# A change to a kernel

A Trainium2 kernel in Tile. Each change is traced through the code before it is run; then its result is given, and at the end why.

## The inputs

From the reference program:

~~~python
D_MODEL = 1024
BATCH = 1
SEQ = 512
DEPTH = 2
GRID_W = 64
CTX_LEN = 256
N_BRANCH = 3
N_MOD = 6
ATTN_HEADS = D_MODEL // 256
ATTN_HD = 64
ATTN_VD = 2 * ATTN_HD
ATTN_W = ATTN_HEADS * ATTN_VD
QBLOCK = 128
ROPE_BASE = 10000.0
ROPE_AXIS_DIM = ATTN_HD // 2
ROPE_FREQS = ROPE_AXIS_DIM // 2
LAMBDA_INIT_BASE = 0.8
LAMBDA_INIT_AMP = 0.6
LAMBDA_INIT_RATE = 0.3
POOL_WINDOWS = (2, 4, 8, 16)
POOL_GROUPS = len(POOL_WINDOWS)
POOL_W = D_MODEL // 2
POOL_GC = POOL_W // POOL_GROUPS
HYENA_W = D_MODEL // 2
HYENA_ORDER = 2
HYENA_SHORT = 3
HYENA_BANDS = 16
HYENA_EMB = 2 * HYENA_BANDS + 1
HYENA_FFN = 64
HYENA_FAST_DECAY = 0.3
HYENA_SLOW_DECAY = 1.5
HYENA_TARGET = 1e-2
FFN_HIDDEN = -(-(8 * D_MODEL) // (3 * 256)) * 256
Q0 = 0
K0 = Q0 + ATTN_W
V0 = K0 + ATTN_W
P0 = V0 + ATTN_W
H0 = P0 + POOL_W
G0 = H0 + (HYENA_ORDER + 1) * HYENA_W
IN_W = G0 + N_BRANCH * D_MODEL
EPS = 1e-6
kernel_name = 'hybrid_diffattn_pool_hyena_dit'
~~~

The reference program's inputs, by name, type and shape:

~~~text
x: float32 [1, 512, 1024]
c: float32 [1, 1024]
ctx: float32 [1, 256, 1024]
c_ctx: float32 [1024]
w_mod: float32 [2, 1024, 6144]
b_mod: float32 [2, 6144]
norm1_g: float32 [2, 1024]
norm2_g: float32 [2, 1024]
w_in: float32 [2, 1024, 6656]
lam_qk: float32 [2, 4, 64]
subln_g: float32 [2, 128]
w_attn_o: float32 [2, 512, 1024]
w_pool: float32 [2, 4, 128, 128]
pool_scale: float32 [2, 512]
w_pool_o: float32 [2, 512, 1024]
w_short: float32 [2, 3, 1536]
b_short: float32 [2, 1536]
hf_w1: float32 [2, 33, 64]
hf_b1: float32 [2, 64]
hf_freq1: float32 [2, 64]
hf_w2: float32 [2, 64, 64]
hf_b2: float32 [2, 64]
hf_freq2: float32 [2, 64]
hf_w3: float32 [2, 64, 2048]
hy_bias: float32 [2, 2, 512]
w_hy_o: float32 [2, 512, 1024]
w_out: float32 [2, 1024, 1024]
w_ffn_in: float32 [2, 1024, 5632]
w_ffn_out: float32 [2, 2816, 1024]
final_g: float32 [1024]
~~~

## The kernel

This version passes the check below. Parts that the changes do not touch are left out, as marked.

~~~python
import math
from contextlib import ExitStack
import numpy as np
import concourse.bass as bass
import concourse.tile as tile
from concourse import mybir
from concourse._compat import with_exitstack
F32 = mybir.dt.float32
F32R = mybir.dt.float32r
AF = mybir.ActivationFunctionType
ALU = mybir.AluOpType
AX = mybir.AxisListType
P = 128
D = 1024
L = 512
C = 256
T = L + C
KD = 8
FH = 22
HEADS = 4
EPS = 1e-6
WIN = (2, 4, 8, 16)
PADC = 8
MAGIC = 12582912.0
INV2PI = 0.15915494309189535
PI_LO = 3.1415925
# ... lines 27 to 30 left out
NCOL = 121
FFN_PARTS = ((6, 6, 5, 5), (8, 7, 7))
GF = (((1, 1, 0), (0, 1, 1)) * 3 + ((1, 1, 1), (1, 2, 2)), ((2, 1, 2), (2, 1, 2), (2, 1, 2), (2, 2, 2)))
GF0 = (2, 0)
def constants():
    f = np.float32
    c = {}
    c["ident"] = np.eye(P, dtype=f)
    w = 2.0 * np.pi * (np.arange(P) + 0.5) / 256.0
    s = np.arange(P)
    ang = s[:, None] * w[None, :]
    c["dft"] = np.stack([np.cos(ang), -np.sin(ang)], 1).astype(f)
    ang = w[:, None] * (s[None, :] + 128)
    c["idft"] = np.stack([np.cos(ang) / 128.0, -np.sin(ang) / 128.0], 1).astype(f)
    sg = np.where(s % 2 == 0, 1.0, -1.0)
# ... lines 46 to 63 left out
    for n, base in ((L, 0), (C, L)):
        t01 = np.linspace(0.0, 1.0, n, dtype=np.float64).astype(f)
        tr = np.arange(n, dtype=f)
        an = (f(2.0 * math.pi) * tr)[:, None] * bands[None, :] / f(n)
        zz = np.concatenate([t01[:, None], np.cos(an), np.sin(an)], -1).astype(f)
        ex = np.exp(-t01[:, None] * deltas[None, :]).astype(f)
        nb = n // P
        z[:, 0, base:base + n] = zz.T
# ... lines 72 to 74 left out
        for m in range(-nb, nb):
            if m >= 0:
                v = ex[128 * m:128 * (m + 1)]
            else:
                t = 128 * (-m) - np.arange(P)
                v = np.where((t < n)[:, None], ex[np.minimum(t, n - 1)], 0.0)
            i = m + nb
            dec[q0 + i // 2, :, i % 2, :] = v
# ... lines 83 to 86 left out
    for g, wd in enumerate(WIN):
        hf = wd // 2
        for i in range(hf):
            edge[g, 0, i] = wd / (i + hf)
            edge[g, 1, i] = wd / (2 * hf - i) if i else 1.0
    c["edge"] = np.broadcast_to(edge.reshape(1, 64), (P, 64)).copy()
    return c
def layouts(inp):
    d = {}
    x = np.concatenate([inp["x"][0], inp["ctx"][0]], 0)
    d["ht"] = np.ascontiguousarray(x.T).reshape(KD, P, T)
    d["cc"] = np.ascontiguousarray(np.stack([inp["c"][0], inp["c_ctx"]], -1).reshape(KD, P, 2).transpose(1, 0, 2))
    cols = np.empty((2, P, NCOL), np.float32)
    for l in range(2):
        for r, n in ((R_N1, "norm1_g"), (R_N2, "norm2_g"), (R_BM, "b_mod"), (R_SUB, "subln_g"),
                     (R_PS, "pool_scale"), (R_WS, "w_short"), (R_BS, "b_short")):
            v = inp[n][l].reshape(-1, P)
            cols[l, :, r:r + v.shape[0]] = v.T
        for i, n in enumerate(("hf_b1", "hf_freq1", "hf_b2", "hf_freq2")):
            cols[l, 0:64, R_HF + i] = inp[n][l]
            cols[l, 64:128, R_HF + i] = inp[n][l]
    d["cols"] = cols
    def tiles(w, n):
        k, m = w.shape[1] // P, w.shape[2] // n
        return np.ascontiguousarray(w.reshape(-1, k, P, m, n).transpose(0, 3, 2, 1, 4)).reshape(-1, m, P, k * n)
    d["w_mod_first"] = tiles(inp["w_mod"][0:1, :, 0:2 * D], P)
    d["w_in"] = tiles(inp["w_in"], P)
    d["w_out"] = tiles(inp["w_out"], P)
    d["w_ffn_in"] = tiles(inp["w_ffn_in"], P)
    d["w_ffn_out"] = tiles(inp["w_ffn_out"], P)
    for n in ("w_attn_o", "w_pool_o", "w_hy_o"):
        d[n] = tiles(inp[n], 2 * P)
    for n in ("w_mod", "lam_qk", "w_pool", "hf_w1", "hf_w2", "hf_w3", "hy_bias", "final_g"):
        d[n] = np.ascontiguousarray(inp[n])
    return d
@with_exitstack
def build(ctx: ExitStack, tc: tile.TileContext, io: dict, out: bass.AP, dbg=None):
    nc = tc.nc
    V, A, PE, SP, G = nc.vector, nc.scalar, nc.tensor, nc.sync, nc.gpsimd
    cst = ctx.enter_context(tc.tile_pool(name="cst", bufs=1))
    sm = ctx.enter_context(tc.tile_pool(name="sm", bufs=4))
    wp = ctx.enter_context(tc.tile_pool(name="wp", bufs=2))
    keep = ctx.enter_context(tc.tile_pool(name="keep", bufs=1))
    dr = ctx.enter_context(tc.tile_pool(name="dr", bufs=1, space=bass.MemoryType.DRAM))
    uid = [0]
    def nm(s):
        uid[0] += 1
        return f"{s}{uid[0]}"
    ph = {}
    def phase(name, **tags):
        st = ExitStack()
        ph["pool"] = st.enter_context(tc.tile_pool(name=name, bufs=1, reuse_waits="tile"))
        ph["tags"] = tags
        return st
    def PT(tag, n, shape, dt=F32):
        size, cnt = ph["tags"][tag]
        assert int(np.prod(shape[1:])) * 4 <= size, (tag, n, shape)
        return ph["pool"].tile(shape, dt, tag=tag, name=nm(n), bufs=cnt)
    def TA(n, dt=F32R, shape=None):
        return keep.tile(shape or [P, T], dt, tag="a", name=nm(n), bufs=16)
    def TH(n, dt=F32):
        return keep.tile([P, T], dt, tag="h", name=nm(n), bufs=8)
    def TP(n, dt=F32, shape=None):
        return PT("p", n, shape or [P, min(ph["tags"]["p"][0] // 4, T)], dt)
    def TB(n, dt=F32, shape=None):
        return PT("b", n, shape or [P, 512], dt)
    def FB(tag, n, dt=F32, shape=None):
        return PT(tag if tag in ph["tags"] else "b", n, shape or [P, 512], dt)
    def SM(n, w, bufs=4):
        return sm.tile([P, w], F32, tag=f"sm{w}x{bufs}", name=nm(n), bufs=bufs)
    def CT(n, shape, dt=F32):
        return cst.tile(shape, dt, tag=n, name=n)
    ps = {}
    def open_psum(layer):
        st = ExitStack()
        ps["pool"] = st.enter_context(tc.tile_pool(name=f"ps{layer}", bufs=4, space=bass.MemoryType.PSUM))
        ps["layer"] = layer
        return st
    def PX(n="x"):
        return ps["pool"].tile([P, 512], F32, tag="x", name=nm(n), bufs=4)
    LAT, CTX = (0, L), (L, C)
    HALF = ((0, 256), (256, 256))
    class Acc:
        def __init__(self, rng):
            self.rng = rng
            if ps["layer"] == 0:
                t = ps["pool"].tile([P, 1024], F32, tag="d", name=nm("d"), bufs=2)
                self.aps = [t[:, c:c + n] for c, n in rng]
                end = rng[-1][0] + rng[-1][1]
                self.whole = [(t[:, rng[0][0]:end], rng[0][0], end - rng[0][0])]
            else:
                t = ps["pool"].tile([P, 512], F32, tag="d", name=nm("d"), bufs=4)
                self.aps = [t[:, c:c + n] if c < L else PX("dx")[:, 0:n] for c, n in rng]
                self.whole = [(a, c, n) for a, (c, n) in zip(self.aps, rng)]
        def segs(self):
            return [(a, c, n) for a, (c, n) in zip(self.aps, self.rng)]
        def pieces(self):
            return self.whole
    def split_to(hi, lo, src):
        A.copy(hi, src)
        V.tensor_tensor(out=lo, in0=src, in1=hi.bitcast(F32), op=ALU.subtract)
    def units(src, K, mts, xs, rng, evict):
        per = 2 if K <= 4 else 1
        def step(m):
            n = K * per * P
            raw = wp.tile([P, 1024], F32, tag="wr", name=nm("wr"), bufs=3)
            SP.dma_start(out=raw[:, 0:n], in_=src(m))
            wh = wp.tile([P, 1024], F32R, tag="wh", name=nm("wh"), bufs=2)
            wl = wp.tile([P, 1024], F32R, tag="wl", name=nm("wl"), bufs=2)
# ... lines 196 to 198 left out
            for j in range(per):
                acc = Acc(rng)
                for k in range(K):
                    for pi, (w, xi) in enumerate(((wh, 0), (wh, 1), (wl, 0))):
                        c0 = (k * per + j) * P
                        for o, c, nn in acc.segs():
                            PE.matmul(o, w[:, c0:c0 + P], x[k][xi][:, c:c + nn],
                                      start=(k == 0 and pi == 0), stop=(k == K - 1 and pi == 2))
                evict(m + j, acc)
        return [lambda m=m: step(m) for m in mts]
    def rstd(src, n, inv_n, name):
        t = SM(name + "t", n)
        V.tensor_scalar(out=t[:], in0=src, scalar1=inv_n, scalar2=EPS, op0=ALU.mult, op1=ALU.add)
        s = SM(name + "s", n)
        A.activation(s[:], t[:], AF.Sqrt)
        r = SM(name + "r", n)
        V.reciprocal(r[:], s[:])
        q = SM(name + "q", n)
        V.tensor_tensor(out=q[:], in0=r[:], in1=r[:], op=ALU.mult)
        V.tensor_tensor(out=q[:], in0=q[:], in1=t[:], op=ALU.mult)
        V.tensor_scalar(out=q[:], in0=q[:], scalar1=-0.5, scalar2=1.5, op0=ALU.mult, op1=ALU.add)
        r2 = SM(name + "z", n)
        V.tensor_tensor(out=r2[:], in0=r[:], in1=q[:], op=ALU.mult)
        return r2
    def spread(r, j0, n):
        dg = TB("dg")
        for j in range(n):
            V.tensor_scalar(out=dg[:, j * P:(j + 1) * P], in0=ident[:], scalar1=r[:, j0 + j:j0 + j + 1],
                            scalar2=None, op0=ALU.mult)
        o = PX("sp")
        PE.matmul(o[:, 0:n * P], ones[:], dg[:, 0:n * P], start=True, stop=True)
        return o[:, 0:n * P]
    def sumsq_add(st, hk, c0, n):
        cs = slice(c0, c0 + n)
        if c0 not in st:
            st[c0] = keep.tile([P, L], F32, tag="ssq", name=nm("ssq"), bufs=2)
            A.activation(st[c0][:, 0:n], hk[:, cs], AF.Square)
        else:
            sq = TB("sq")
            A.activation(sq[:, 0:n], hk[:, cs], AF.Square)
            V.tensor_tensor(out=st[c0][:, 0:n], in0=st[c0][:, 0:n], in1=sq[:, 0:n], op=ALU.add)
    def stats(src, n):
        o = PX("st")
        for j in range(n):
            PE.matmul(o[:, j:j + 1], src[:, j * P:(j + 1) * P], ones[:, 0:1], start=True, stop=True)
        return o[:, 0:n]
    def norm_range(hs, st, rng, g, sh, a):
        c0, n = rng
        s = 0 if c0 < L else 1
        r = rstd(stats(st[c0], n // P), n // P, 1.0 / D, "n")
        b = spread(r, 0, n // P)
        cs = slice(c0, c0 + n)
        for k in range(KD):
            if len(a) <= k:
                a.append((TA("ah"), TA("al")))
            hi, lo = a[k]
            t = TB("nt")
            V.scalar_tensor_tensor(out=t[:, 0:n], in0=hs[k][:, cs], scalar=g[s][:, k:k + 1], in1=b,
                                   op0=ALU.mult, op1=ALU.mult)
            A.activation(hi[:, cs], t[:, 0:n], AF.Identity, bias=sh[s][:, k:k + 1])
            V.scalar_tensor_tensor(out=lo[:, cs], in0=t[:, 0:n], scalar=sh[s][:, k:k + 1],
                                   in1=hi[:, cs].bitcast(F32), op0=ALU.add, op1=ALU.subtract)
    cols = [CT(f"cols{l}", [P, NCOL]) for l in range(2)]
    mods = [CT(f"mod{l}", [P, 48, 2]) for l in range(2)]
    cact = CT("cact", [P, 8, 2])
    def first_norm(hs):
        o = PX("mo")
        ov = o[:, 0:16].rearrange("p (m v) -> p m v", v=2)
        acc = [[TB("ma") for _ in range(2)] for _ in range(2)]
        st, sp = {}, {}
        for i in range(8):
            hv = [TA("wm", F32, [P, 512]) for _ in range(2)]
            for h in range(2):
                SP.dma_start(out=hv[h][:], in_=io["w_mod_first"][0, 8 + i, :, h * 512:(h + 1) * 512])
            if i < 4:
                t = PT("y", "wm", [P, 1024])
            elif i < 7:
                t = wp.tile([P, 1024], F32, tag="wr", name=nm("wr"), bufs=3)
            else:
                t = PT("u", "wm", [P, 1024])
            SP.dma_start(out=t[:], in_=io["w_mod"][0][i * P:(i + 1) * P, 0:1024])
            if i < 4:
                for k in (2 * i, 2 * i + 1):
                    SP.dma_start(out=hs[k][:], in_=io["ht"][k])
            for k in range(8):
                PE.matmul(ov[:, i, :], hv[k // 4][:, (k % 4) * P:(k % 4 + 1) * P], cact[:, k, :],
                          start=(k == 0), stop=(k == 7))
            for v in range(2):
                for h in range(2):
                    src = t[:, h * 512:(h + 1) * 512]
                    if i == 0:
                        V.tensor_scalar(out=acc[v][h][:], in0=src, scalar1=cact[:, i, v:v + 1], scalar2=None,
                                        op0=ALU.mult)
                    else:
                        V.scalar_tensor_tensor(out=acc[v][h][:], in0=src, scalar=cact[:, i, v:v + 1],
                                               in1=acc[v][h][:], op0=ALU.mult, op1=ALU.add)
            if i < 4:
                for k in (2 * i, 2 * i + 1):
                    for c0, n in (LAT, CTX):
                        sumsq_add(st, hs[k], c0, n)
            elif i == 4:
                for c0, n in (LAT, CTX):
                    r = rstd(stats(st[c0], n // P), n // P, 1.0 / D, "n")
                    sp[c0] = spread(r, 0, n // P)
            elif i < 7:
                c0, n = (LAT, CTX)[i - 5]
                for k in range(8):
                    V.tensor_tensor(out=hs[k][:, c0:c0 + n], in0=hs[k][:, c0:c0 + n], in1=sp[c0], op=ALU.mult)
        for v in range(2):
            for m in range(8):
                PE.matmul(o[:, 16 + v * 8 + m:17 + v * 8 + m], acc[v][m // 4][:, (m % 4) * P:(m % 4 + 1) * P],
                          ones[:, 0:1], start=True, stop=True)
        for v in range(2):
            V.tensor_tensor(out=mods[0][:, 8:16, v], in0=ov[:, :, v], in1=cols[0][:, R_BM + 8:R_BM + 16],
                            op=ALU.add)
            V.tensor_tensor(out=mods[0][:, 0:8, v], in0=o[:, 16 + v * 8:24 + v * 8],
                            in1=cols[0][:, R_BM:R_BM + 8], op=ALU.add)
        g, sh = norm_cols(0, 0, 2)
        a = []
        for k in range(8):
            hi, lo = TA("ah"), TA("al")
            for s, (c0, n) in enumerate((LAT, CTX)):
                cs = slice(c0, c0 + n)
                A.activation(hi[:, cs], hs[k][:, cs], AF.Identity, scale=g[s][:, k:k + 1], bias=sh[s][:, k:k + 1])
                V.tensor_scalar(out=hs[k][:, cs], in0=hs[k][:, cs], scalar1=g[s][:, k:k + 1],
                                scalar2=sh[s][:, k:k + 1], op0=ALU.mult, op1=ALU.add)
                V.tensor_tensor(out=lo[:, cs], in0=hs[k][:, cs], in1=hi[:, cs].bitcast(F32), op=ALU.subtract)
            a.append((hi, lo))
        return a
    def mod_steps(l, n, nv):
        for hf in range(2):
            acc = [FB("fl", "ma") for _ in range(nv)]
            for k in range(8):
                raw = FB("fx", "mr")
                SP.dma_start(out=raw[:], in_=io["w_mod"][l][k * P:(k + 1) * P,
                                                           n * 1024 + hf * 512:n * 1024 + (hf + 1) * 512])
                for v in range(nv):
                    sc = cact[:, k, v:v + 1]
                    if k == 0:
                        V.tensor_scalar(out=acc[v][:], in0=raw[:], scalar1=sc, scalar2=None, op0=ALU.mult)
                    else:
                        V.scalar_tensor_tensor(out=acc[v][:], in0=raw[:], scalar=sc, in1=acc[v][:],
                                               op0=ALU.mult, op1=ALU.add)
                if k < 7:
                    yield False, nv
            o = PX("mo")
            for v in range(nv):
                for m in range(4):
# ... lines 347 to 349 left out
            for v in range(nv):
                V.tensor_tensor(out=mods[l][:, m0:m0 + 4, v], in0=o[:, v * 4:v * 4 + 4],
                                in1=cols[l][:, R_BM + m0:R_BM + m0 + 4], op=ALU.add)
            yield True, nv
    background = []
    whole = [True]
    def step():
        while background:
            try:
                whole[0], cost = next(background[0])
                return cost
            except StopIteration:
                background.pop(0)
        return None
    def pump(n=1):
        while n > 0:
            c = step()
            if c is None:
                return
            n -= c
    def settle():
        while not whole[0]:
            step()
    def finish(n=0):
        while len(background) > n and step() is not None:
            pass
    def norm_cols(l, which, nv):
# ... lines 377 to 379 left out
        for v in range(nv):
            t = CT(nm(f"g{l}{which}{v}"), [P, 8])
            V.scalar_tensor_tensor(out=t[:], in0=mods[l][:, sc * 8:sc * 8 + 8, v], scalar=1.0,
                                   in1=cols[l][:, r:r + 8], op0=ALU.add, op1=ALU.mult)
            s = CT(nm(f"s{l}{which}{v}"), [P, 8])
            V.tensor_copy(s[:], mods[l][:, (sc - 1) * 8:sc * 8, v])
            g.append(t)
            sh.append(s)
        return g, sh
    HY0 = dict(fm=(3072, 4), mh=(3072, 2), b=(2048, 10), y=(4096, 4), w=(4096, 1), u=(6144, 2),
               kl=(14336, 1), kc=(6144, 1))
    HY1 = dict(fm=(2048, 4), b=(2048, 13), y=(4096, 4), u=(6144, 2), kl=(14336, 2))
    psum = open_psum(0)
    pst = phase("hyena0", **HY0)
    SP.dma_start(out=cact[:], in_=io["cc"])
    SP.dma_start(out=cols[0][:], in_=io["cols"][0])
    ident = CT("ident", [P, P])
    SP.dma_start(out=ident[:], in_=io["ident"])
    ones = CT("ones", [P, P])
    V.memset(ones[:], 1.0)
    A.activation(cact[:], cact[:], AF.Silu)
    dfth, dftl, idfth, idftl = (CT(n, [P, 2, P], F32R) for n in ("dfth", "dftl", "idfth", "idftl"))
    idft = CT("idft", [P, 2, P])
    sgn = CT("sgn", [P, 2])
    def transforms():
        dft = TB("dftraw")
        SP.dma_start(out=dft[:, 0:256], in_=io["dft"].rearrange("p r f -> p (r f)"))
        SP.dma_start(out=idft[:], in_=io["idft"])
        SP.dma_start(out=sgn[:], in_=io["sgn"])
        split_to(dfth[:].rearrange("p r f -> p (r f)"), dftl[:].rearrange("p r f -> p (r f)"), dft[:, 0:256])
        split_to(idfth[:], idftl[:], idft[:])
    def sin_of(dst, src, b, f):
        w = src.shape[1]
        x, t = FB("fx", "sx")[:, 0:w], FB("fx", "sn")[:, 0:w]
        V.tensor_scalar(out=x, in0=src, scalar1=b, scalar2=f, op0=ALU.add, op1=ALU.mult)
        V.tensor_scalar(out=t, in0=x, scalar1=INV2PI, scalar2=MAGIC, op0=ALU.mult, op1=ALU.add)
        V.tensor_scalar(out=t, in0=t, scalar1=-MAGIC, scalar2=None, op0=ALU.add)
        for cc in (C1, C2, C3):
            V.scalar_tensor_tensor(out=x, in0=t, scalar=-cc, in1=x, op0=ALU.mult, op1=ALU.add)
        V.tensor_scalar(out=x, in0=x, scalar1=PI_LO, scalar2=-PI_LO, op0=ALU.min, op1=ALU.max)
        A.activation(dst, x, AF.Sin)
    def mlp_steps(l, res):
        W = T if l == 0 else L
        rng = [LAT, CTX] if l == 0 else [LAT]
        z = [FB("fx", "z", F32, [P, W]) if l else PT("fm", "z", [P, W]) for _ in range(2)]
        for d in range(2):
            SP.dma_start(out=z[d][0:33, 0:W], in_=io["zt"][:, d, 0:W])
        w12 = FB("fx", "w12", shape=[P, 2, 64])
        SP.dma_start(out=w12[0:33, 0, :], in_=io["hf_w1"][l])
        SP.dma_start(out=w12[0:64, 1, :], in_=io["hf_w2"][l])
        SP.dma_start(out=w12[64:128, 1, :], in_=io["hf_w2"][l])
        w3 = PT("w", "w3", [P, 2, 512])
        for d in range(2):
            SP.dma_start(out=w3[64 * d:64 * d + 64].rearrange("p o c -> p (o c)"),
                         in_=io["hf_w3"][l][:, d * 1024:(d + 1) * 1024])
        hh, hl = PT("mh", "fhh", [P, W], F32R), PT("mh", "fhl", [P, W], F32R)
        res.append((hh, hl, w3))
        cl = cols[l]
        def out():
            if l:
                return [(PX("ml")[:], 0, L)]
            return Acc(rng).segs()
        h = z
        for i in range(2):
            acc = out()
            for d in range(2):
                rs = slice(64 * d, 64 * d + 64)
                ks = rs if i else slice(0, 33)
                for o, c0, nn in acc:
                    PE.matmul(o[rs, :], w12[ks, i, :], h[d][ks, c0:c0 + nn], start=True, stop=True)
            hn = FB("fx", "fh", F32, [P, W]) if l else PT("fm", "fh", [P, W])
            for o, c0, nn in acc:
                sin_of(hn[:, c0:c0 + nn], o, cl[:, R_HF + 2 * i:R_HF + 1 + 2 * i],
                       cl[:, R_HF + 1 + 2 * i:R_HF + 2 + 2 * i])
            h = [hn, hn]
            yield False, 5
        split_to(hh[:, 0:W], hl[:, 0:W], h[0][:, 0:W])
        yield False, 1
    def w3_cols(mlp, cg):
        w = FB("fl", "w3s", F32R, [P, 2, 2, P])
        src = mlp[2][:, :, cg * P:(cg + 1) * P]
        A.copy(w[:, 0], src)
        V.tensor_tensor(out=w[:, 1], in0=src, in1=w[:, 0].bitcast(F32), op=ALU.subtract)
        return w
    def filter_steps(l, mlp, cg, lat, rinv, seg_out):
        hh, hl, _ = mlp
        w3 = w3_cols(mlp, cg)
        nb = 4 if lat else 2
        base = 0 if lat else L
        q0 = 0 if lat else 4
        cc = slice(cg * P, cg * P + P)
        acc = FB("fl", "fa", shape=[P, 2, 2, P])
        af = acc[:].rearrange("p b o c -> p (b o c)")
        pairs = [-4, -2, 2, 0] if lat else [-2, 0]
        G = {}
        def seg(dl, cur, cb, pr, pb):
            K, done = seg_out(dl + nb - 1)
            for r in range(2):
                V.scalar_tensor_tensor(
                    out=K[:, :, r, :],
                    in0=cur[1 - r][:, cb * 256:cb * 256 + 256].rearrange("p (o c) -> p o c", o=2),
                    scalar=sgn[:, r:r + 1],
                    in1=pr[r][:, pb * 256:pb * 256 + 256].rearrange("p (o c) -> p o c", o=2),
                    op0=ALU.mult, op1=ALU.add)
            done()
        brow = FB("fl", "brow", shape=[1, 2, 256])
        SP.dma_start(out=brow[:, 0, :].rearrange("q (o c) -> q o c", o=2), in_=io["hy_bias"][l:l + 1, :, cc])
        for n, p in enumerate(pairs):
            o = PX("fg")
            for b in range(2):
                m = p + b
                if m >= 0:
                    rows, c0 = slice(0, 64), base + 128 * m
                else:
                    rows, c0 = slice(64, 128), base + 128 * (-m - 1)
                ov = o[:, b * 256:b * 256 + 256]
                PE.matmul(ov, hh[rows, c0:c0 + P], w3[rows, 0], start=True, stop=False)
                PE.matmul(ov, hh[rows, c0:c0 + P], w3[rows, 1], start=False, stop=False)
                PE.matmul(ov, hl[rows, c0:c0 + P], w3[rows, 0], start=False, stop=True)
            dc = FB("fx", "dec", shape=[P, 2, P])
            SP.dma_start(out=dc[:], in_=io["dec"][q0 + (p + nb) // 2, cg])
# ... lines 501 to 512 left out
            split_to(gh[:], gl[:], gf)
            yield False, 2
            if p == 0:
                o = PX("fn")
                for b in range(2):
                    PE.matmul(o[0:1, 0:256], ones[:, 0:1], acc[:, b].rearrange("p o c -> p (o c)"),
                              start=(b == 0), stop=(b == 1))
                V.tensor_tensor(out=brow[:, 1, :], in0=o[0:1, 0:256], in1=brow[:, 0, :], op=ALU.mult)
                o = PX("fc")
                for oo in range(2):
                    for b in range(2):
                        PE.matmul(o[:, oo:oo + 1], acc[:, b, oo, :], ones[:, 0:1], start=(b == 0), stop=(b == 1))
                V.reciprocal(rinv, o[:, 0:2])
            re, im = PX("gre"), PX("gim")
            for o, r in ((re, 0), (im, 1)):
                PE.matmul(o[:], dfth[:, r, :], gh[:], start=True, stop=False)
                PE.matmul(o[:], dfth[:, r, :], gl[:], start=False, stop=False)
                if r == 0 and p == 0:
                    PE.matmul(o[:, 0:256], ones[0:1, :], brow[:, 1, :], start=False, stop=False)
                PE.matmul(o[:], dftl[:, r, :], gh[:], start=False, stop=True)
            sre, sim = FB("fg", "sre"), FB("fg", "sim")
            A.copy(sre[:], re[:])
            A.copy(sim[:], im[:])
            G[p] = (sre, sim)
            if p > -nb and p <= 0:
                seg(p, (re, im), 0, G[p - 2], 1)
            seg(p + 1, (re, im), 1, G[p], 0)
            if lat and p == 0:
                seg(2, G[2], 0, G[0], 1)
            yield False, 2
    def spectra(l, mlp, cg, lat):
        rinv = SM("rinv", 2, bufs=8)
        K = PT("kl" if lat else "kc", "K", [P, 7 if lat else 3, 2, 2, P])
        for _ in filter_steps(l, mlp, cg, lat, rinv[:], lambda i: (K[:, i], lambda: None)):
            pass
        return K, rinv
    rinv1 = CT("rinv1", [P, 4, 2])
    ksp = dr.tile([4, P, 7, 512], F32, name="ksp")
    def spectra_steps():
        res = []
        yield from mlp_steps(1, res)
        def place(cg, i):
            t = FB("fx", "K", F32, [P, 2, 2, P])
            return t, lambda: SP.dma_start(out=ksp[cg, :, i, :], in_=t[:].rearrange("p o r c -> p (o r c)"))
        for cg in range(4):
            yield from filter_steps(1, res[0], cg, True, rinv1[:, cg, :], lambda i, cg=cg: place(cg, i))
        yield True, 0
    def forward(vh, vl, nb):
        u = PT("u", "U", [P, 3, nb, P])
        w = nb * P
        for r in range(2):
            o = PX("ur")
            PE.matmul(o[:, 0:w], dfth[:, r, :], vh[:, 0:w], start=True, stop=False)
            PE.matmul(o[:, 0:w], dfth[:, r, :], vl[:, 0:w], start=False, stop=False)
            PE.matmul(o[:, 0:w], dftl[:, r, :], vh[:, 0:w], start=False, stop=True)
            A.copy(u[:, 1 + r].rearrange("p b c -> p (b c)"), o[:, 0:w])
            if r == 1:
                A.activation(u[:, 0].rearrange("p b c -> p (b c)"), o[:, 0:w], AF.Copy, scale=-1.0)
        return u
    def spectral(K, oo, U, nb):
        y = PT("y", "Y", [P, nb, 2, P])
        for j in range(nb):
            i0 = nb - 1 - j
            for r in range(2):
# ... lines 577 to 581 left out
                else:
                    t = PT("y", "T", [P, nb, 2, P])
                    V.tensor_tensor(out=t[:], in0=ub, in1=kb, op=ALU.mult)
                    V.tensor_tensor(out=y[:], in0=y[:], in1=t[:], op=ALU.add)
        return y
    class Conv:
        def __init__(self, l, mlp, cg, lat):
            self.l, self.mlp, self.cg, self.lat = l, mlp, cg, lat
            self.nb = 4 if lat else 2
            self.w = self.nb * P
            self.base = 0 if lat else L
            self.ready = False
        def filt(self):
            if not self.ready:
                if self.l:
                    self.K, self.rinv = PT("kl", "K", [P, 7, 2, 2, P]), rinv1[:, self.cg, :]
                    SP.dma_start(out=self.K[:].rearrange("p i o r c -> p (i o r c)"),
                                 in_=ksp[self.cg].rearrange("p i f -> p (i f)"))
                else:
                    self.K, self.rinv = spectra(self.l, self.mlp[0], self.cg, self.lat)
                self.ready = True
# ... lines 603 to 617 left out
        def first(self):
            self.y = spectral(self.K, 0, self.U, self.nb)
# ... lines 620 to 634 left out
        def second(self):
            nb, w = self.nb, self.w
            ds = slice(self.base, self.base + w)
            y = spectral(self.K, 1, self.U, nb)
            o = PX("yo")
            for i in range(nb):
                for r in range(2):
                    PE.matmul(o[:, i * P:(i + 1) * P], y[:, i, r, :], idft[:, r, :], start=(r == 0), stop=(r == 1))
            V.scalar_tensor_tensor(out=self.x2[:, ds], in0=o[:, 0:w], scalar=self.rinv[:, 1:2],
                                   in1=self.x2[:, ds], op0=ALU.mult, op1=ALU.mult)
    swap = list(range(16, 32)) + list(range(0, 16))
    def layer(l, a, hs, pst, prepare):
        last = l == 1
        cx = not last
        W = T if cx else L
        cl = cols[l]
        rng = [LAT, CTX] if cx else [LAT]
# ... lines 652 to 654 left out
        mlp = []
        convs = [Conv(l, mlp, cg, lat) for cg in range(4) for lat in streams]
        if l:
            hsp = dr.tile([KD, P, T], F32, name=f"hsp{l}")
# ... lines 659 to 662 left out
        ysp = dr.tile([4, P, T], F32, name=f"ysp{l}")
        gsp = dr.tile([24, P, T], F32, name=f"gsp{l}")
        def gate(mt, acc):
            g = TP("gt") if "p" in ph["tags"] else TH("gt")
            for o, c0, nn in acc.pieces():
                A.activation(g[:, c0:c0 + nn], o, AF.Sigmoid)
            SP.dma_start(out=gsp[mt - 28, :, 0:W], in_=g[:, 0:W])
        gates = units(win, 8, range(28, 52), a, rng, gate)
        def fill(n):
            for _ in range(n):
                if gates:
                    gates.pop(0)()
        fm = {}
        def short(mt, acc):
            j = mt - 16
            y = TH("x2") if j >= 8 else PT("fm", "fm", [P, W])
            for o, c0, nn in acc.pieces():
                A.activation(y[:, c0:c0 + nn], o, AF.Identity, scale=cl[:, R_WS + 12 + j:R_WS + 13 + j],
                             bias=cl[:, R_BS + j:R_BS + j + 1])
            for tap, (a0, b0) in ((0, (1, 0)), (24, (0, 1))):
                for o, c0, nn in acc.segs():
                    V.scalar_tensor_tensor(out=y[:, c0 + a0:c0 + nn - b0], in0=o[:, b0:nn - a0],
                                           scalar=cl[:, R_WS + tap + j:R_WS + tap + j + 1],
                                           in1=y[:, c0 + a0:c0 + nn - b0], op0=ALU.mult, op1=ALU.add)
            fm[j] = y
        def hin(cg):
            for u in units(win, 8, [16 + cg, 20 + cg, 24 + cg], a, rng, short):
                u()
# ... lines 691 to 740 left out
        def vtok(mt, acc):
            hi, lo = PT("kv", "vth", [P, T], F32R), PT("kv", "vtl", [P, T], F32R)
            for v, c0, n in acc.segs():
                vf = TB("vf")
                A.copy(vf[:, 0:n], v)
                o = PX("vtp")
                for j in range(n // P):
                    PE.transpose(o[:, j * P:(j + 1) * P], vf[:, j * P:(j + 1) * P], ident[:])
                split_to(hi[:, c0:c0 + n], lo[:, c0:c0 + n], o[:, 0:n])
            qkv[mt % 4]["v"] = (hi, lo)
        def qkv_units(h):
            return (units(win, 8, [8 + h], a, [LAT, CTX], vtok) + units(win, 8, [4 + h], a, [LAT, CTX], roped)
                    + units(win, 8, [h], a, rng, roped))
# ... lines 754 to 817 left out
        def sub_stats(ot):
            o = PX("st")
            for c0, n in rng:
                sq = TB("osq")
                A.activation(sq[:, 0:n], ot[:, c0:c0 + n], AF.Square)
                for j in range(n // P):
                    PE.matmul(o[:, c0 // P + j:c0 // P + j + 1], sq[:, j * P:(j + 1) * P], ones[:, 0:1],
                              start=True, stop=True)
            return rstd(o[:, 0:W // P], W // P, 1.0 / P, "o")
        def sub_norm(ot, r):
            for c0, n in rng:
                b = spread(r, c0 // P, n // P)
                cs = slice(c0, c0 + n)
                V.scalar_tensor_tensor(out=ot[:, cs], in0=ot[:, cs], scalar=subg[:, l:l + 1], in1=b,
                                       op0=ALU.mult, op1=ALU.mult)
        LP = PADC + L + PADC
        PB = LP + C + PADC
        mixed = []
        def pool(mt, acc):
            g = mt - 12
            u, n1, n2 = (PT("pp", "pu", [P, PB if cx else LP]) for _ in range(3))
# ... lines 839 to 883 left out
            def fill(n=1):
                for _ in range(n):
                    if dense:
                        dense.pop(0)()
            def rest(n):
                while left and left[0][0] <= n:
                    left.pop(0)[1]()
# ... lines 891 to 915 left out
        def split_all(ts):
            res = []
            for t in ts:
                hi, lo = TP("sh", F32R), TP("sl", F32R)
                split_to(hi[:, 0:W], lo[:, 0:W], t[:, 0:W])
                res.append((hi, lo))
            return res
        mg = {}
        if cx:
            for n in (2, 3, 4):
                background.append(mod_steps(0, n, 2))
        def gated(i, acc):
            g = TP("gl")
            SP.dma_start(out=g[:, 0:W], in_=gsp[i, :, 0:W])
            for o, c0, nn in acc.pieces():
                V.tensor_tensor(out=g[:, c0:c0 + nn], in0=o, in1=g[:, c0:c0 + nn], op=ALU.mult)
            return g
        def ev_p(d, acc):
            mg[d] = gated(8 + d, acc)
        def ev_a(d, acc):
            g = gated(d, acc)
            V.tensor_tensor(out=mg[d][:, 0:W], in0=mg[d][:, 0:W], in1=g[:, 0:W], op=ALU.add)
        ms = {}
        def ev_y(d, acc):
            g = gated(16 + d, acc)
            V.tensor_tensor(out=g[:, 0:W], in0=mg[d][:, 0:W], in1=g[:, 0:W], op=ALU.add)
            hi, lo = TA("gh"), TA("gl2")
            split_to(hi[:, 0:W], lo[:, 0:W], g[:, 0:W])
            ms[d] = (hi, lo)
        def branch(name, ts, ev):
            xs = split_all(ts)
            for u in units(lambda m: io[name][l, m // 2], 4, range(0, 8, 2), xs, rng, ev):
                u()
                pump(2)
# ... lines 950 to 952 left out
        for j in range(4):
            t = TH("yl")
            SP.dma_start(out=t[:, 0:W], in_=ysp[j, :, 0:W])
            yl.append(t)
        branch("w_hy_o", yl, ev_y)
        if cx:
            finish(2)
            settle()
        pst.close()
        pst = (phase("ffn0", p=(4 * T, 15), b=(2048, 4), mh=(2048, 2), w=(4096, 1), fl=(2048, 3), fg=(2048, 6),
                     fx=(2048, 7)) if cx else phase("ffn1", p=(2048, 32), b=(2048, 12)))
        h2 = {}
        st2 = {}
        def ev_out(d, acc):
            for o, c0, nn in acc.segs():
                if d not in h2:
                    h2[d] = TH("h")
                    SP.dma_start(out=h2[d][:, 0:W], in_=hsp[d, :, 0:W])
                cs = slice(c0, c0 + nn)
                s = 0 if c0 < L else 1
                V.scalar_tensor_tensor(out=h2[d][:, cs], in0=o, scalar=mods[l][:, 16 + d, s:s + 1],
                                       in1=h2[d][:, cs], op0=ALU.mult, op1=ALU.add)
                sumsq_add(st2, h2[d], c0, nn)
        a = []
        nxt = []
        for r in cuts:
# ... lines 979 to 984 left out
            norm_range([h2[d] for d in range(8)], st2, r, g2, s2, a)
        hs = [h2[d] for d in range(8)]
        if cx:
            background.append(mod_steps(0, 5, 2))
            for n in range(6):
                background.append(mod_steps(1, n, 2 if n < 2 else 1))
            background.append(spectra_steps())
        f0 = 0
        st3 = {}
        sg, hid = {}, {}
        def ev_gate(f, acc):
            if f not in sg:
                sg[f] = TP("si")
            for o, c0, nn in acc.pieces():
                A.activation(sg[f][:, c0:c0 + nn], o, AF.Silu)
        def ev_up(mt, acc):
            f = mt - FH
            if f not in hid:
                hid[f] = (TP("hh", F32R), TP("hl", F32R))
            hi, lo = hid[f]
            for o, c0, nn in acc.pieces():
                cs = slice(c0, c0 + nn)
                V.tensor_tensor(out=sg[f][:, cs], in0=o, in1=sg[f][:, cs], op=ALU.mult)
                split_to(hi[:, cs], lo[:, cs], sg[f][:, cs])
        def ffn_in(f, r, n=3):
            wsrc = lambda m: io["w_ffn_in"][l, m]
            for u in units(wsrc, 8, [f], a, r, ev_gate) + units(wsrc, 8, [FH + f], a, r, ev_up):
                u()
                pump(n)
        for pi, n in enumerate(FFN_PARTS[l]):
# ... lines 1015 to 1021 left out
            for f in fs:
                ffn_in(f, rng)
            def ev_h(d, acc):
                for o, c0, nn in acc.segs():
                    cs = slice(c0, c0 + nn)
                    s = 0 if c0 < L else 1
                    V.scalar_tensor_tensor(out=hs[d][:, cs], in0=o, scalar=mods[l][:, 40 + d, s:s + 1],
                                           in1=hs[d][:, cs], op0=ALU.mult, op1=ALU.add)
                    if final:
                        sumsq_add(st3, hs[d], c0, nn)
            for r in ([[c] for c in cuts] if final else [rng]):
                for u in units(lambda m: io["w_ffn_out"][l, m][:, f0 * P:(f0 + n) * P], n, range(8),
                               [hid[f] for f in range(f0, f0 + n)], r, ev_h):
                    u()
                    pump(3)
                if final and last:
                    finish_out(hs, st3, r[0])
                elif final and r[0] == LAT:
                    norm_range(hs, st3, LAT, *norm_cols(1, 0, 2), nxt)
            f0 += n
        finish()
        pst.close()
        return hs, st3, nxt
    gb = []
    def finish_out(hs, st, r):
        c0, n = r
        if not gb:
            for i in range(2):
                gb.append(TB("gb"))
                SP.dma_start(out=gb[i][:], in_=io["final_g"][i * 512:(i + 1) * 512].partition_broadcast(P))
        rr = rstd(stats(st[c0], n // P), n // P, 1.0 / D, "f")
        for j in range(n // P):
            for hf in range(2):
                o = PX("fo")
                for k in range(4):
                    PE.transpose(o[:, k * P:(k + 1) * P], hs[hf * 4 + k][:, c0 + j * P:c0 + (j + 1) * P], ident[:])
                t = TB("fo")
                V.scalar_tensor_tensor(out=t[:], in0=o[:], scalar=rr[:, j:j + 1],
                                       in1=gb[hf][:], op0=ALU.mult, op1=ALU.mult)
                SP.dma_start(out=out[0, c0 + j * P:c0 + (j + 1) * P, hf * 512:(hf + 1) * 512], in_=t[:])
    hs = [TH("h") for _ in range(KD)]
    a0 = first_norm(hs)
    def first_filters(mlp):
        for _ in mlp_steps(0, mlp):
            pass
        transforms()
    edge = CT("edge", [P, 4, 2, 8])
    SP.dma_start(out=edge[:], in_=io["edge"].rearrange("p (g s i) -> p g s i", g=4, s=2))
    SP.dma_start(out=cols[1][:], in_=io["cols"][1])
    lrow = TB("lrow", shape=[1, 2, 4, 64])
    SP.dma_start(out=lrow[:], in_=io["lam_qk"].rearrange("(o l) q d -> o l q d", o=1))
    lam_p = TB("lamp", shape=[1, 4, 64])
    lr = lrow[:].rearrange("o l (a b) d -> o (l a) b d", b=2)
    V.tensor_tensor(out=lam_p[:], in0=lr[:, :, 0, :], in1=lr[:, :, 1, :], op=ALU.mult)
    lam_s = CT("lams", [1, 8])
    V.tensor_reduce(out=lam_s[:, 0:4], in_=lam_p[:], axis=AX.X, op=ALU.add)
    A.activation(lam_s[:, 4:8], lam_s[:, 0:4], AF.Exp)
    lam_init = [0.8 - 0.6 * math.exp(-0.3 * l) for l in range(2)]
    lam_d = CT("lamd", [1, 2])
    for l in range(2):
        V.tensor_tensor(out=lam_d[:, l:l + 1], in0=lam_s[:, 4 + 2 * l:5 + 2 * l],
                        in1=lam_s[:, 5 + 2 * l:6 + 2 * l], op=ALU.subtract)
        V.tensor_scalar(out=lam_d[:, l:l + 1], in0=lam_d[:, l:l + 1], scalar1=lam_init[l], scalar2=-1.0,
                        op0=ALU.add, op1=ALU.mult)
    o = PX("lm")
    PE.matmul(o[:, 0:2], ones[0:1, :], lam_d[:], start=True, stop=True)
    nlam = CT("nlam", [P, 2])
    V.tensor_copy(nlam[:], o[:, 0:2])
    subg = CT("subg", [P, 2])
    for l in range(2):
        V.tensor_scalar(out=subg[:, l:l + 1], in0=cols[l][:, R_SUB:R_SUB + 1],
                        scalar1=1.0 - lam_init[l], scalar2=None, op0=ALU.mult)
    hs, st, a1 = layer(0, a0, hs, pst, first_filters)
    psum.close()
    psum = open_psum(1)
    pst = phase("hyena1", **HY1)
    g1, s1 = norm_cols(1, 0, 2)
    norm_range(hs, st, CTX, g1, s1, a1)
    layer(1, a1, hs, pst, lambda mlp: None)
    psum.close()
_OUT = (1, L, D)
def kernel(**inputs):
    import concourse.bacc as bacc
    from concourse.bass_utils import run_bass_kernel_spmd
    nc = bacc.Bacc("TRN2", target_bir_lowering=False, num_devices=1)
    arrays, io = {}, {}
    data = layouts({n: np.asarray(a) for n, a in inputs.items()})
    data.update(constants())
    for n, a in data.items():
        arrays[f"in_{n}_dram"] = a
        io[n] = nc.dram_tensor(f"in_{n}_dram", a.shape, mybir.dt.from_np(a.dtype), kind="ExternalInput").ap()
    out = nc.dram_tensor("out_0_dram", _OUT, F32, kind="ExternalOutput").ap()
    with tile.TileContext(nc) as tc:
        build(tc, io, out)
    r = run_bass_kernel_spmd(nc, [arrays], core_ids=[0])
    return r.results[0]["out_0_dram"]
~~~

## The check

Each version is built for the chip and then run in the instruction-level simulator with its race detector on. The run must end, and the outputs must be finite and agree with the reference within bounds. A version can fail by a data race, a semaphore race, a deadlock, NaN or inf, wrong values, a read of memory that it has not written, or a refusal by the build. The simulator fills memory that was never written with NaN and refuses most reads of bytes that still belong to an earlier tile. Tile gives a tile its slot at its first write; tiles of one tag take their slots in the order in which the code first writes them, while other ready work may be reordered; a deadlock over slots is found when the kernel is built.

## Change 1, to the kernel above

~~~diff
--- before.py
+++ after.py
@@ -116,7 +116,7 @@
     d["w_ffn_out"] = tiles(inp["w_ffn_out"], P)
     for n in ("w_attn_o", "w_pool_o", "w_hy_o"):
         d[n] = tiles(inp[n], 2 * P)
-    for n in ("w_mod", "lam_qk", "w_pool", "hf_w1", "hf_w2", "hf_w3", "hy_bias", "final_g"):
+    for n in ("x", "ctx", "w_mod", "lam_qk", "w_pool", "hf_w1", "hf_w2", "hf_w3", "hy_bias", "final_g"):
         d[n] = np.ascontiguousarray(inp[n])
     return d
 @with_exitstack
@@ -261,49 +261,59 @@
     cols = [CT(f"cols{l}", [P, NCOL]) for l in range(2)]
     mods = [CT(f"mod{l}", [P, 48, 2]) for l in range(2)]
     cact = CT("cact", [P, 8, 2])
-    def first_norm(hs):
+    def first_norm(hs, more):
         o = PX("mo")
         ov = o[:, 0:16].rearrange("p (m v) -> p m v", v=2)
         acc = [[TB("ma") for _ in range(2)] for _ in range(2)]
-        st, sp = {}, {}
+        big = PT("kl", "xt", [P, 3, 1024])
+        xt = [big[:, i] for i in range(3)] + [PT("u", "xt", [P, 1024])[:] for _ in range(2)]
+        xt.append(PT("kc", "xt", [P, 1024])[:])
+        ss = SM("ss", 6)
         for i in range(8):
+            if i < 3:
+                for j in (2 * i, 2 * i + 1):
+                    src = io["x"][0, j * P:(j + 1) * P] if j < 4 else io["ctx"][0, (j - 4) * P:(j - 3) * P]
+                    SP.dma_start(out=xt[j], in_=src)
             hv = [TA("wm", F32, [P, 512]) for _ in range(2)]
             for h in range(2):
                 SP.dma_start(out=hv[h][:], in_=io["w_mod_first"][0, 8 + i, :, h * 512:(h + 1) * 512])
-            if i < 4:
-                t = PT("y", "wm", [P, 1024])
-            elif i < 7:
-                t = wp.tile([P, 1024], F32, tag="wr", name=nm("wr"), bufs=3)
+            src = io["w_mod"][0][i * P:(i + 1) * P, 0:1024]
+            if i < 7:
+                t = PT("y", "wm", [P, 1024]) if i < 4 else wp.tile([P, 1024], F32, tag="wr", name=nm("wr"), bufs=3)
+                SP.dma_start(out=t[:], in_=src)
+                rows = [t[:, 0:512], t[:, 512:1024]]
             else:
-                t = PT("u", "wm", [P, 1024])
-            SP.dma_start(out=t[:], in_=io["w_mod"][0][i * P:(i + 1) * P, 0:1024])
-            if i < 4:
-                for k in (2 * i, 2 * i + 1):
-                    SP.dma_start(out=hs[k][:], in_=io["ht"][k])
+                rows = [PT("mh", "wm", [P, 512])[:] for _ in range(2)]
+                for h in range(2):
+                    SP.dma_start(out=rows[h], in_=src[:, h * 512:(h + 1) * 512])
             for k in range(8):
                 PE.matmul(ov[:, i, :], hv[k // 4][:, (k % 4) * P:(k % 4 + 1) * P], cact[:, k, :],
                           start=(k == 0), stop=(k == 7))
             for v in range(2):
                 for h in range(2):
-                    src = t[:, h * 512:(h + 1) * 512]
                     if i == 0:
-                        V.tensor_scalar(out=acc[v][h][:], in0=src, scalar1=cact[:, i, v:v + 1], scalar2=None,
+                        V.tensor_scalar(out=acc[v][h][:], in0=rows[h], scalar1=cact[:, i, v:v + 1], scalar2=None,
                                         op0=ALU.mult)
                     else:
-                        V.scalar_tensor_tensor(out=acc[v][h][:], in0=src, scalar=cact[:, i, v:v + 1],
+                        V.scalar_tensor_tensor(out=acc[v][h][:], in0=rows[h], scalar=cact[:, i, v:v + 1],
                                                in1=acc[v][h][:], op0=ALU.mult, op1=ALU.add)
-            if i < 4:
-                for k in (2 * i, 2 * i + 1):
-                    for c0, n in (LAT, CTX):
-                        sumsq_add(st, hs[k], c0, n)
-            elif i == 4:
-                for c0, n in (LAT, CTX):
-                    r = rstd(stats(st[c0], n // P), n // P, 1.0 / D, "n")
-                    sp[c0] = spread(r, 0, n // P)
-            elif i < 7:
-                c0, n = (LAT, CTX)[i - 5]
+            if i < 3:
+                for j in (2 * i, 2 * i + 1):
+                    sq = PT("w", "sq", [P, 1024])
+                    A.activation(sq[:], xt[j], AF.Square, accum_out=ss[:, j:j + 1])
+            if i == 2:
+                r = rstd(ss[:], 6, 1.0 / D, "n")
+                for j in range(6):
+                    V.tensor_scalar(out=xt[j], in0=xt[j], scalar1=r[:, j:j + 1], scalar2=None, op0=ALU.mult)
                 for k in range(8):
-                    V.tensor_tensor(out=hs[k][:, c0:c0 + n], in0=hs[k][:, c0:c0 + n], in1=sp[c0], op=ALU.mult)
+                    tp = Acc([LAT, CTX])
+                    for j in range(6):
+                        ap, c0, _ = tp.segs()[j // 4]
+                        PE.transpose(ap[:, j * P - c0:(j + 1) * P - c0], xt[j][:, k * P:(k + 1) * P], ident[:])
+                    for ap, c0, n in tp.pieces():
+                        A.copy(hs[k][:, c0:c0 + n], ap)
+            if i in (3, 5):
+                next(more)
         for v in range(2):
             for m in range(8):
                 PE.matmul(o[:, 16 + v * 8 + m:17 + v * 8 + m], acc[v][m // 4][:, (m % 4) * P:(m % 4 + 1) * P],
@@ -432,16 +442,11 @@
         for d in range(2):
             SP.dma_start(out=w3[64 * d:64 * d + 64].rearrange("p o c -> p (o c)"),
                          in_=io["hf_w3"][l][:, d * 1024:(d + 1) * 1024])
-        hh, hl = PT("mh", "fhh", [P, W], F32R), PT("mh", "fhl", [P, W], F32R)
-        res.append((hh, hl, w3))
         cl = cols[l]
-        def out():
-            if l:
-                return [(PX("ml")[:], 0, L)]
-            return Acc(rng).segs()
+        yield False, 0
         h = z
         for i in range(2):
-            acc = out()
+            acc = [(PX("ml")[:, 0:n], c0, n) for c0, n in rng]
             for d in range(2):
                 rs = slice(64 * d, 64 * d + 64)
                 ks = rs if i else slice(0, 33)
@@ -453,6 +458,8 @@
                        cl[:, R_HF + 1 + 2 * i:R_HF + 2 + 2 * i])
             h = [hn, hn]
             yield False, 5
+        hh, hl = PT("mh", "fhh", [P, W], F32R), PT("mh", "fhl", [P, W], F32R)
+        res.append((hh, hl, w3))
         split_to(hh[:, 0:W], hl[:, 0:W], h[0][:, 0:W])
         yield False, 1
     def w3_cols(mlp, cg):
@@ -1059,12 +1066,16 @@
                 V.scalar_tensor_tensor(out=t[:], in0=o[:], scalar=rr[:, j:j + 1],
                                        in1=gb[hf][:], op0=ALU.mult, op1=ALU.mult)
                 SP.dma_start(out=out[0, c0 + j * P:c0 + (j + 1) * P, hf * 512:(hf + 1) * 512], in_=t[:])
+    res = []
+    mlp0 = mlp_steps(0, res)
+    next(mlp0)
     hs = [TH("h") for _ in range(KD)]
-    a0 = first_norm(hs)
+    a0 = first_norm(hs, mlp0)
+    transforms()
     def first_filters(mlp):
-        for _ in mlp_steps(0, mlp):
+        for _ in mlp0:
             pass
-        transforms()
+        mlp.extend(res)
     edge = CT("edge", [P, 4, 2, 8])
     SP.dma_start(out=edge[:], in_=io["edge"].rearrange("p (g s i) -> p g s i", g=4, s=2))
     SP.dma_start(out=cols[1][:], in_=io["cols"][1])
~~~

### Trace

1. Hunks, in order.
 - `layouts`: "x" and "ctx" become DRAM inputs, shapes (1,512,1024) and (1,256,1024).
 - `first_norm(hs, more)`: the loads of `io["ht"]` and the uses of `sumsq_add`, `stats` and `spread` go. Token-major rows `xt[0..5]` arrive in tags "kl" (one tile of 3x1024), "u" (two) and "kc" (one). `ss` is a 6-column SM tile. The i == 7 weights move from "u" to two "mh" tiles. Squares go to `PT("w", "sq", [P, 1024])` with `accum_out`. At i == 2 come `rstd`, six scalings, 48 transposes into `Acc` (PSUM tag "d") and copies into `hs`. At i = 3 and 5 `next(more)` runs.
 - `mlp_steps`: `hh`, `hl` ("mh") move to the end, `yield False, 0` comes after the `w3` DMA, and the outputs become PX tiles.
 - Bottom: `mlp0` is created and advanced once before `first_norm`; `transforms()` moves forward; `first_filters` drains `mlp0`.

2. DRAM inputs. `io` is filled from `data`, so `io["x"]` and `io["ctx"]` exist. j = 0..3 reads x rows 0..511, and j = 4, 5 reads ctx rows 0..255. Each source is [128,1024], and each `xt[j]` is [128,1024]. The shapes match.

3. Sizes under HY0. "kl" is 14336 bytes and `big` needs 3*1024*4 = 12288. "u" is 6144 x 2 against 4096. "kc" is 6144 x 1 against 4096. "mh" is 3072 x 2 against 2048. "w" is 4096 x 1 against 1024*4 = 4096. The assertion in `PT` passes for all of them, and no tag grew, so no space question arises.

4. PSUM. The layer 0 pool has "x" with 4 slots of one bank and "d" with 2 slots of 1024 fp32, which is two banks: 4 + 4 = 8 banks. `tp = Acc([LAT, CTX])` gives segments at 0..511 and 512..767. For j = 5, `j // 4` = 1, c0 = 512 and the columns are 128..255 of the segment. `pieces()` gives one piece 0..767, and `hs[k][:, 0:768]` is written whole. Transposes use F32 data and the F32 `ident`, which is loaded before this point. The index arithmetic closes.

5. `ss`: are all its columns written before `rstd(ss[:], 6, ...)`? Trips i = 0, 1, 2 write columns 0,1 / 2,3 / 4,5, and i == 2 calls `rstd` after its own two. Each `accum_out` sums 1024 squares per partition, which is the token's sum over D = 1024. `r[:, j]` is then per token, the right scalar for token-major rows. The values are sound.

6. Tag "w": who holds its single slot? `mlp_steps(0, res)` runs to its first yield at `next(mlp0)`, before `first_norm`. The lines executed there include `w3 = PT("w", "w3", [P, 2, 512])` and `SP.dma_start(out=w3[64 * d:64 * d + 64]..., in_=io["hf_w3"][l]...)`. The new `yield False, 0` comes after those DMAs. So the first write of `w3` precedes, in code, the first write of any `sq`. Tiles of one tag are first written in code order, and the count of "w" is 1. Thus `w3` takes the slot, and `sq` for j = 0 has to wait until `w3` is released.

7. When is `w3` released? Its accessors are the two DMAs and the reads in `w3_cols`: `src = mlp[2][:, :, cg * P:(cg + 1) * P]` followed by `A.copy(w[:, 0], src)` and a subtract. `res.append((hh, hl, w3))` hands it on and `mlp.extend(res)` gives it to layer 0. `convs` holds cg 0..3, and `Conv.filt` calls `spectra(self.l, self.mlp[0], ...)` for l = 0, which calls `filter_steps` and then `w3_cols`. The last read of `w3` is therefore the one for cg = 3, deep in layer 0. The order inside `Conv` is partly left out, but those reads are the uses of `w3` in any order.

8. Can those reads all run before `sq`, so that the slot frees itself? `w3_cols` writes `FB("fl", ...)`; HY0 has no "fl", so it is a "b" tile, of 10 slots. Between the first and the last `w3_cols` the "b" tag also supplies `fa`, `brow`, `dec`, `sre`, `sim` and more, in code order. For a lat filter, `pairs` has four entries and each allocates `sre` and `sim`, which makes 8 tiles, besides `w3s`, `fa` and `brow`: 11 already for one filter. The cg = 3 tile can only get a slot when earlier `sre`/`sim` tiles are released.

9. What releases them? They are read in `seg`, which writes `K` through `V.scalar_tensor_tensor(out=K[:, :, r, :], ...)`. For lat, `K = PT("kl", ...)`, with a count of 1. The first "kl" tile in code is now `big`, holding `xt[0..2]`, loaded by DMA at i = 0 and 1. `K` needs `big` released, that is, after all the transposes of `xt[0..2]`.

10. What do those transposes wait for? At i == 2 they read `xt[j]` after `V.tensor_scalar(out=xt[j], in0=xt[j], scalar1=r[:, j:j + 1], ...)`; `r` comes from `rstd(ss[:], ...)`; `ss` comes from `A.activation(sq[:], xt[j], AF.Square, accum_out=...)`; and that writes `sq`, which waits for the slot of `w3`. The ring is complete:
 - `sq` waits for the release of `w3`;
 - that waits for `w3_cols` at cg = 3;
 - that waits for "b" slots;
 - those wait for `seg` at cg = 0;
 - that waits for the "kl" slot of `big`;
 - that waits for the transposes, `r`, `ss` and `sq`.

11. Does any escape exist? Reordering of other ready work cannot help, because `sq` would have to be first written before `w3`, and the tag order forbids that. A second route closes the same ring: the cg = 1 lat `K` needs the cg = 0 lat `K` released after `spectral`, whose `U` follows the layer's input projection of `a0`, which needs `hs`. `phase` passes `reuse_waits="tile"`; how it words the wait does not remove the need for the last reader of `w3` to come first.

12. Remaining places. "mh": `rows` at i == 7 take both slots first, then `hh` and `hl` after the last yield. The rows' readers are the `acc` updates, which do not need the filters, so this order is free. In the "fm" tag, 4 slots serve `z` x 2 and one `fh` per layer, 4 tiles in all. PX("ml") tiles are read by `sin_of` within the step. `transforms()` uses one "b" tile and two direct loads. None of these adds a fault.

13. Weighing. The values, shapes and PSUM use look right. The one fault is the single "w" slot taken by `w3` before `sq`, and it holds on every schedule. Since slots are assigned when the kernel is built, the forecast is that the build finds the wait cycle and stops, before any race or value could be seen.

Verdict before the run: it deadlocks (chance of passing: 3 in 100).

### Result

The version deadlocked.

~~~text
DeadlockException: Deadlock detected!
Tile sq26_144 (needed by I-145, InstActivation from kernel.py::303) is waiting for a slot of tag 'w' of pool 'hyena0' (bufs=1); all of that tag's slots are held by w34_103.
Tile wh116_672 (needed by I-674, InstTensorCopy from kernel.py::186) is waiting for a slot of tag 'wh' of pool 'wp' (bufs=2); all of that tag's slots are held by wh106_550, wh111_611.
Tile wr171_971 (needed by I-972, InstDMACopy from kernel.py::193) is waiting for a slot of tag 'wr' of pool 'wp' (bufs=3); all of that tag's slots are held by wr115_670, wr148_818, wr153_876.
Tile K123_736 (needed by I-771, InstTensorScalarPtr from kernel.py::485) is waiting for a slot of tag 'kc' of pool 'hyena0' (bufs=1); all of that tag's slots are held by xt21_122.
If the tiles on a line above must be live at the same time, raise bufs= for their tag or give some of them another tag.
  line 1125, in kernel: with tile.TileContext(nc) as tc:
~~~

## Trying a fix

Steps 6 and 10 found this. `sq26_144` is the first square; `w34_103`, the early `w3`, holds the one "w" slot. `K123_736` waits on `xt21_122`, the "kc" side of that ring; the `wh` and `wr` lines follow. The squares need slots freed inside `first_norm`: tag "y".

~~~diff
--- before.py
+++ after.py
@@ -300,5 +300,5 @@
             if i < 3:
                 for j in (2 * i, 2 * i + 1):
-                    sq = PT("w", "sq", [P, 1024])
+                    sq = PT("y", "sq", [P, 1024])
                     A.activation(sq[:], xt[j], AF.Square, accum_out=ss[:, j:j + 1])
             if i == 2:
~~~

Tag "y" has 4 slots of 4096 bytes, just what a square needs, so no space total grows. Ten tiles, four `wm` and six `sq`, now pass through it in `first_norm`. A `wm` tile ends with its `acc` updates and an `sq` with its own activation, neither of which needs the filters, so no ring remains. The "b", "fm", "mh", "x" and 6-column `SM` counts also drain in order. The chief risk is a value or layout fault that the deadlock hid. Chance of passing: 88 in 100.

The patched version passed the check.

The run confirms that "y" removes the wait ring and that no second fault shows in the simulator; the patched version was not run on a chip. The patch cures the fault. Another place to mend, which was not run, is `w3`, whose allocation and DMAs could follow `yield False, 0`, at the price of their early load.

## Why change 1 failed

The rule is that tiles of one tag are first written in code order, so in a tag with one slot a later tile needs the earlier one's last reader to finish without it. The change broke this by running `next(mlp0)` before `first_norm` and putting the squares in "w". Before it, `w3` was the tile of "w" in the printed phase, and the squares went to `TB("sq")` or the "ssq" tiles.

On a chip. The build stops while the instructions are being ordered, so no program exists and nothing reaches a chip.

The trace in hindsight. The deciding steps are 6 and 7: `w3` is written before `sq` in a tag with one slot and is read until cg = 3.

Step 12 is false in "`hh` and `hl` after the last yield": they follow the second `yield False, 5`, and `yield False, 1` comes after them. Its "4 tiles in all" for "fm" counts the tiles of `mlp_steps` only: `short` also draws `PT("fm", "fm", [P, W])`.

Steps 9 and 10 close the ring through "kl" and `big`, while the message shows the wait on "kc". Both tiles are released only by transposes that need `r`, so the ring stands, but the "kl" wait is not shown. The "b" wait of step 8 is not listed either.

Step 11's second route rests on left-out lines of `Conv`. The pass of the patched version settles that values, PSUM use and the "mh" order hold in the simulator.

To carry over. When a generator is advanced earlier so that its long-lived tile is written sooner, check every tile that now comes after it in that tag: once all the tag's slots are held, a later tile waits until one of their holders is released, and that release must not depend on the later tile. With one slot, the holder is the long-lived tile itself.
